# A change to a kernel

A Trainium2 kernel in Tile. Each change is traced through the code before it is run; then its result is given, and at the end why.

## The inputs

From the reference program:

~~~python
D_MODEL = 1024
BATCH = 1
SEQ = 512
DEPTH = 1
DEC_BATCH = 8
DEC_SEQ = 1
PAST_LEN = 256
PAGE_SIZE = 128
SSM_EXPAND = 2
D_INNER = SSM_EXPAND * D_MODEL
SSM_HEAD_DIM = 64
N_SSM_HEADS = D_INNER // SSM_HEAD_DIM
SSM_GROUPS = 4
SSM_STATE = 128
SSM_CONV = 4
CONV_DIM = D_INNER + 2 * SSM_GROUPS * SSM_STATE
SSD_CHUNK = 128
N_ATT_HEADS = 16
ATT_HEAD_DIM = 64
N_KV_HEADS = 4
Q_PER_KV = N_ATT_HEADS // N_KV_HEADS
ATT_WIDTH = N_ATT_HEADS * ATT_HEAD_DIM
ATT_SCALE = ATT_HEAD_DIM ** -0.5
ROPE_DIM = ATT_HEAD_DIM // 4
ROPE_THETA = 500000.0
CMP_LEN = 32
CMP_STRIDE = 16
CMP_HIDDEN = 2 * ATT_HEAD_DIM
SEL_LEN = 64
SEL_TOPK = 16
WINDOW = 512
Q_BLOCK = 128
N_KV_STREAMS = 4
N_KV_PROJ = 6
D_FF = 2816
FFN_CONV = 3
EPS = 1e-6
NEG = -1e30
BIG = 1e30
TINY = 1e-30
IN_SIZES = (D_INNER, CONV_DIM, N_SSM_HEADS, ATT_WIDTH, N_KV_PROJ * N_KV_HEADS * ATT_HEAD_DIM, 3 * N_ATT_HEADS, 2 * D_MODEL)
D_IN_PROJ = sum(IN_SIZES)
kernel_name = "hybrid_ssd_nsa_convffn_adaln_step"
~~~

The reference program's inputs, by name, type and shape:

~~~text
x_prompt: float32 [1, 512, 1024]
x_sample: float32 [8, 1, 1024]
c_prompt: float32 [1, 1024]
c_sample: float32 [8, 1024]
cache_nsa_kv: float32 [20, 128, 4, 4, 64]
page_table: int32 [8, 2]
cache_win_kv: float32 [8, 256, 2, 4, 64]
state_ssm: float32 [8, 32, 64, 128]
state_ssm_conv: float32 [8, 3, 3072]
state_ffn_conv: float32 [8, 2, 5632]
ada_w: float32 [1024, 6144]
ada_b: float32 [6144]
norm1_w: float32 [1024]
norm2_w: float32 [1024]
final_norm_w: float32 [1024]
w_in: float32 [1024, 9808]
ssm_conv_w: float32 [4, 3072]
ssm_conv_b: float32 [3072]
ssm_dt_bias: float32 [32]
ssm_A_log: float32 [32]
ssm_D: float32 [32]
ssm_norm_w: float32 [2048]
cmp_pe_k: float32 [32, 64]
cmp_w1_k: float32 [32, 64, 128]
cmp_w2_k: float32 [128, 64]
cmp_pe_v: float32 [32, 64]
cmp_w1_v: float32 [32, 64, 128]
cmp_w2_v: float32 [128, 64]
w_ssm_out: float32 [2048, 1024]
w_att_out: float32 [1024, 1024]
w_out: float32 [1024, 1024]
ffn_w_up: float32 [1024, 5632]
ffn_conv_w: float32 [3, 5632]
ffn_conv_b: float32 [5632]
ffn_w_down: float32 [2816, 1024]
~~~

## The kernel

This version passes the check below. Parts that the changes do not touch are left out, as marked.

~~~python
import numpy as np
import concourse.bacc as bacc
import concourse.bass as bass
import concourse.tile as tile
from concourse import mybir
from concourse.bass_utils import run_bass_kernel_spmd
F32 = mybir.dt.float32
F32R = mybir.dt.float32r
BF16 = mybir.dt.bfloat16
I32 = mybir.dt.int32
AF = mybir.ActivationFunctionType
ALU = mybir.AluOpType
AX = mybir.AxisListType
PSUM = bass.MemoryType.PSUM
DRAM = bass.MemoryType.DRAM
P = 128
DM = 1024
SEQ = 512
NB = 8
T = SEQ + NB
KD = DM // P
NF = 22
NPAGE = 20
PAST = 256
# ... lines 25 to 31 left out
    tiles = []
# ... lines 33 to 37 left out
    def add(name, cols):
        names.append(name)
        tiles.append(list(cols))
# ... lines 41 to 74 left out
F_CHUNKS = [(0, 8), (8, 8), (16, 6)]
# ... lines 76 to 94 left out
def layout(a):
# ... lines 96 to 112 left out
    dn = _tiled(a["ffn_w_down"])
    for i, (k0, nk) in enumerate(F_CHUNKS):
        r[f"w_dn{i}"] = np.ascontiguousarray(dn[:, :, k0:k0 + nk])
# ... lines 116 to 138 left out
    selh = np.zeros((32, 16, P), f)
    for t in range(16):
        selh[2 * t, t, :64] = 1
        selh[2 * t + 1, t, 64:] = 1
    r["selh"] = selh
# ... lines 144 to 202 left out
class Weights:
    def __init__(self, nc, pool, jobs, order, raws=3, parts=2):
        self.nc, self.pool, self.jobs, self.raws, self.parts = nc, pool, jobs, raws, parts
# ... lines 206 to 212 stand in the diff
            i = self.loaded
            src, nk, _ = self.jobs[self.order[i]]
            t = self.pool.tile([P, 1024], F32, name=f"wr{i}", tag="wr", bufs=self.raws)
            self.nc.sync.dma_start(t[:, :nk * P], src)
            self.raw[i] = t
# ... lines 218 to 229 stand in the diff
            hi = self.pool.tile([P, 1024], F32R, name=f"wh{i}", tag="wh", bufs=self.parts)
            lo = self.pool.tile([P, 1024], F32R, name=f"wl{i}", tag="wl", bufs=self.parts)
            self.nc.scalar.activation(hi[:, :n], raw[:, :n], AF.Copy)
# ... lines 233 to 238 stand in the diff
        self.ready += 1
        self.load()
    def get(self, key):
        i = self.taken
        if self.dry:
            self.order.append(key)
        assert self.order[i] == key, (self.order[i], key)
        if self.ready <= i:
            self.prepare()
        assert self.ready > i
# ... lines 249 to 256 stand in the diff
        self.order, self.plan, self.windows = order, plan, []
        self.dump = dump or (lambda name, ap: None)
        self.done = set()
        self.n = 0
    def t(self, pool, tag, shape, bufs=1, dt=F32):
        self.n += 1
        return pool.tile(list(shape), dt, name=f"{tag}_{self.n}", tag=tag, bufs=bufs)
    def ps_d(self):
        return self.t(self.ps, "d", [P, 1024], 2)
    def ps_s(self, tag="s"):
        return self.t(self.ps, tag, [P, 512], 4)
    def mm(self, out, l, r, start=True, stop=True):
        return self.nc.tensor.matmul(out, lhsT=l, rhs=r, start=start, stop=stop)
    def tt(self, out, a, b, op, eng=None):
        return (eng or self.nc.vector).tensor_tensor(out=out, in0=a, in1=b, op=op)
    def stt(self, out, a, s, b, op0, op1):
        return self.nc.vector.scalar_tensor_tensor(out=out, in0=a, scalar=s, in1=b, op0=op0, op1=op1)
    def ts(self, out, a, s1, s2=None, op0=ALU.mult, op1=None, eng=None):
        if s2 is None:
            return (eng or self.nc.vector).tensor_scalar(out=out, in0=a, scalar1=s1, scalar2=None, op0=op0)
        return (eng or self.nc.vector).tensor_scalar(out=out, in0=a, scalar1=s1, scalar2=s2, op0=op0, op1=op1)
    def act(self, out, a, func=AF.Copy, bias=None, scale=1.0, accum=None):
        kw = {}
        if bias is not None:
            kw["bias"] = bias
        if accum is not None:
            kw["accum_out"] = accum
        return self.nc.scalar.activation(out, a, func, scale=scale, **kw)
    def c(self, name, i=None, n=1):
        o, w = CONST_OFF[name]
        if i is None:
# ... lines 288 to 290 left out
    def bc(ap, axis, n):
        u = ap.unsqueeze(axis)
        s = list(u.shape)
        s[axis] = n
        return u.to_broadcast(s)
    def need(self, flag):
        while flag not in self.done:
            yield None
    def run(self, main, side=None):
# ... lines 300 to 303 left out
        alive = [main is not None, side is not None]
# ... lines 305 to 312 left out
        while any(alive):
            c = step(0) if alive[0] else 0.0
            blocked = c is None
            assert not blocked or alive[1], "the main stream waits for nothing"
            credit += (c or 0.0) * ratio
            while alive[1] and (credit > 0 or blocked or not alive[0]):
                d = step(1)
                if d is None:
                    assert alive[0] and not blocked, "both streams wait"
                    break
                credit -= d
                if blocked:
# ... lines 325 to 331 stand in the diff
            l = wh[:, k * P:k * P + m], wl[:, k * P:k * P + m]
            r = hi(k), lo(k)
            for j, (a, b) in enumerate(((0, 0), (0, 1), (1, 0))):
# ... lines 335 to 347 stand in the diff
        cp = self.cp
        self.cst = self.t(cp, "cst", [P, CONST_W])
        nc.sync.dma_start(self.cst, A["const"])
# ... lines 351 to 356 left out
    def ada(self, nb):
        d = self.ps_s()
        for kh in range(2):
            w = self.W.get(("ada", nb, kh))
            for k in range(4):
                q = k
# ... lines 363 to 369 stand in the diff
        yield 0.0
        d2 = self.ps_s()
        for i in range(2):
            self.mm(d2[:, i * 16:(i + 1) * 16], s[:, i * P:(i + 1) * P], self.c("sel9"))
        self.tt(self.mod[:, 2 * nb:2 * nb + 2, :], d2[:, 0:32].rearrange("p (a b) -> p a b", a=2),
                self.bc(self.c("ada_b", 2 * nb, 2), 2, 16), ALU.add)
        yield 400.0
    def rstd(self, src, width, out):
        self.act(out, src, AF.Ln, bias=self.c("eps"), scale=1.0 / width)
        self.act(out, out, AF.Exp, scale=-0.5)
    def colsum(self, d, src, start, stop):
        for c0, t0, n in ((OFF, 0, 512 - OFF), (512, 512 - OFF, T - 512 + OFF)):
            self.mm(d[:, c0:c0 + n], self.c("ones"), src[:, t0:t0 + n], start=start, stop=stop)
    def modulate(self, x, rstd_t, k, scale, shift, hi, lo):
        self.tt(x[:, k, :], x[:, k, :], rstd_t, ALU.mult)
    def phase_a(self):
        nc, A, cp = self.nc, self.A, self.cp
        with self.tc.tile_pool(name="pa", bufs=1) as pa:
# ... lines 388 to 390 left out
            self.W.load()
# ... lines 392 to 396 left out
            self.ts(self.sc, tn, 0.5)
# ... lines 398 to 410 left out
            def adas():
                for nb in range(8):
                    yield from self.ada(nb)
# ... lines 414 to 416 left out
            self.stt(a1, self.mod[:, 8:16, :], 1.0, self.bc(self.c("n1w"), 2, 16), ALU.add, ALU.mult)
# ... lines 418 to 420 left out
            self.h_hi = self.t(cp, "S16", [P, KD, T], 4, F32R)
            self.h_lo = self.t(cp, "S16", [P, KD, T], 4, F32R)
            for k in range(KD):
                self.ts(x[:, k, 0:SEQ], x[:, k, 0:SEQ], a1[:, k, 0:1], sh[:, k, 0:1], ALU.mult, ALU.add)
                self.act(self.h_hi[:, k, :], x[:, k, :])
                self.tt(self.h_lo[:, k, :], x[:, k, :], self.h_hi[:, k, :], ALU.subtract,
                        self.nc.gpsimd if k % 2 else None)
            self.dump("h", x)
    def setup_b(self):
        nc, A, cp, pb = self.nc, self.A, self.cp, self.pb
        self.convo = self.t(pb, "convo", [P, 24, 27])
        self.cwh = self.t(pb, "cwh", [P, 24, 4])
        self.ts(self.cwh, self.c("cw").rearrange("p (a b) -> p a b", a=24), 0.5)
        self.cbh = self.t(pb, "cbh", [P, 24])
        self.ts(self.cbh, self.c("cb"), 0.5)
# ... lines 436 to 440 left out
        g = nc.gpsimd
        for k in range(3):
            dst = self.cs_s if k == 0 else tmp
# ... lines 444 to 450 stand in the diff
        self.Y1 = self.t(cp, "S16", [P, KD, T], 4)
        self.SQ = self.t(cp, "SQ", [P, T])
        nc.gpsimd.memset(self.SQ, 0.0)
    def misc(self):
        nc, pb, cp = self.nc, self.pb, self.cp
        d = yield from self.in_tile(("misc", 0))
# ... lines 457 to 463 left out
        self.ts(ga, ga, 0.5, 0.5, ALU.mult, ALU.add)
        r = S("r")
        r = r[0:32]
        self.ts(r, x, 0.0, op0=ALU.max)
# ... lines 468 to 470 left out
        self.act(e, e, AF.Exp)
        u = S("u")
        u = u[0:32]
        self.ts(u, e, 1.0, op0=ALU.add)
# ... lines 475 to 479 left out
        self.ts(eq, u, 1.0, op0=ALU.is_equal)
        self.ts(u, u, 1.0, op0=ALU.subtract)
# ... lines 482 to 489 left out
        self.act(a, self.c("alog")[0:32], AF.Exp)
        self.ts(a, a, -1.0)
        dta = e
        self.ts(dta, dt, a)
        cs = x
        one = u
        nc.vector.memset(one, 1.0)
        for c in range(4):
            sl = slice(c * P, (c + 1) * P)
            nc.vector.tensor_tensor_scan(cs[:, sl], one[:, sl], dta[:, sl], 0.0, ALU.mult, ALU.add)
        for g in range(4):
            nc.sync.dma_start(self.dr_cs[g].rearrange("c r l -> r c l"),
                              cs[8 * g:8 * g + 8, 0:SEQ].rearrange("r (c l) -> r c l", c=4))
        yield 0.0
        ps = self.ps_s()
        ps = ps.rearrange("p (a c r) -> p a c r", a=4, c=4)
        for c in range(4):
            sl = slice(c * P, (c + 1) * P)
            nc.tensor.transpose(ps[:, 0, c, :], cs[:, sl], self.ident[0:32, 0:32])
            nc.tensor.transpose(ps[:, 1, c, :], dt[:, sl], self.ident[0:32, 0:32])
        self.ncs = self.t(pb, "ncs", [P, 4, 32])
        self.ts(self.ncs, ps[:, 0], -1.0)
# ... lines 512 to 516 left out
        self.act(sa[:, 1, :], dta[:, SEQ:T], AF.Exp)
        ps2 = self.ps_s()
        for t in range(16):
            self.mm(ps2[:, t * 16:(t + 1) * 16], self.selh[:, t, :], sa.rearrange("p a b -> p (a b)"))
# ... lines 521 to 523 left out
        ps3 = self.ps_s()
# ... lines 525 to 535 left out
        self.dump("cs", cs)
        self.done.add("dt")
        yield 500.0
    def conv_tile(self, name, i, dst):
        nc, pb = self.nc, self.pb
        d = yield from self.in_tile(name)
# ... lines 542 to 552 left out
    def z_tile(self, t, dst):
        pb = self.pb
        d = yield from self.in_tile(("z", t))
# ... lines 556 to 560 left out
    def group_in(self, g):
        pb = self.pb
        X = self.t(pb, "X", [P, 4, T], 2)
        BC = self.t(pb, "BC", [P, 2, T], 2)
        self.X[g], self.BC[g] = X, BC
        yield from self.conv_tile(("B", g), 16 + g, BC[:, 0, :])
        yield from self.conv_tile(("C", g), 20 + g, BC[:, 1, :])
        for t in range(4):
            yield from self.conv_tile(("x", 4 * g + t), 4 * g + t, X[:, t, :])
        self.done.add(("in", g))
    def group_z(self, g):
        Z = self.t(self.pb, "Z", [P, 4, T], 1)
        self.Z[g] = Z
        for t in range(4):
            yield from self.z_tile(4 * g + t, Z[:, t, :])
# ... lines 576 to 643 stand in the diff
                nc.vector.tensor_copy(Hn, pst3)
# ... lines 645 to 657 stand in the diff
        nc.sync.dma_start(self.A["o_ssmp"][g], H.rearrange("p r d -> p (r d)"))
        self.done.add(("ssd", g))
    def gate(self, g, yd, sl):
        nc, pb = self.nc, self.pb
        n = sl.stop - sl.start
        Z, Y = self.Z[g], self.Y[g]
        self.tt(yd, yd, Z[:, :, sl], ALU.mult)
        sq = self.t(pb, "sq", [P, 4, n], 1)
        self.act(sq, yd, AF.Square)
        self.tt(yd, yd, self.bc(self.c("snw", 4 * g, 4), 2, n), ALU.mult, nc.gpsimd)
        self.act(Y[:, 0, :, sl], yd)
        self.tt(Y[:, 1, :, sl], yd, Y[:, 0, :, sl], ALU.subtract)
        self.tt(sq[:, 0:2], sq[:, 0:2], sq[:, 2:4], ALU.add, nc.gpsimd)
        self.tt(sq[:, 0], sq[:, 0], sq[:, 1], ALU.add, nc.gpsimd)
        self.tt(self.SQ[:, sl], self.SQ[:, sl], sq[:, 0], ALU.add, nc.gpsimd)
    def ssm_step(self, g):
        nc, pb = self.nc, self.pb
        yield from self.need(("in", g))
        yield from self.need("dt")
        X, BC = self.X[g], self.BC[g]
        pq = self.ps_s()
        for j in range(2):
            nc.tensor.transpose(pq[0:NB, j * P:(j + 1) * P], BC[:, j, SEQ:T], self.ident)
# ... lines 681 to 689 stand in the diff
        ys = self.t(pb, "ys", [P, 4, NB], 2)
        yield 200.0
        st = {}
        def load(b):
            st[b] = self.t(pb, "st", [P, 4, P], 2)
            nc.sync.dma_start(st[b], self.A["sst"][g, b])
        load(0)
        for b in range(NB):
# ... lines 698 to 709 stand in the diff
        yd = self.t(pb, "yds", [P, 4, NB], 2)
        self.tt(yd, X[:, :, SEQ:T], self.bc(self.c("D", 4 * g, 4), 2, NB), ALU.mult, nc.gpsimd)
        self.tt(yd, yd, ys, ALU.add)
        self.gate(g, yd, slice(SEQ, T))
        self.dump(f"y{g}", self.Y[g])
        self.done.add(("ssm", g))
        yield 0.0
    def y1(self, g):
        yield from self.need(("ssm", g))
        Y = self.Y[g]
        for j in range(4):
            w = self.W.get(("so", g, j))
# ... lines 722 to 728 stand in the diff
                    self.tt(self.Y1[:, n, :], self.Y1[:, n, :], d[:, OFF:OFF + T], ALU.add)
        self.Y[g] = None
# ... lines 731 to 739 left out
    def cmp_tile(self, h):
        nc, pc = self.nc, self.pc
        d = yield from self.in_tile(("cmp", h))
# ... lines 743 to 755 left out
    def setup_c(self):
        nc, A, pc = self.nc, self.A, self.pc
        self.ropet = self.t(self.mid, "rope", [P, 2, T])
        nc.sync.dma_start(self.ropet, A["rope"])
        pg = self.t(self.mid, "page", [P, 16], dt=I32)
        nc.sync.dma_start(pg, A["page"][0].partition_broadcast(P))
        io = self.t(self.mid, "iota", [P, 16], dt=I32)
        nc.gpsimd.iota(io, [[0, 16]], base=0, channel_multiplier=1)
        self.idx = self.t(self.mid, "idx", [P, 16], dt=I32)
        self.stt(self.idx, pg, P, io, ALU.mult, ALU.add)
        mid = self.mid
        self.kc_hi = self.t(mid, "kc_hi", [P, 4, 32], dt=F32R)
        self.kc_lo = self.t(mid, "kc_lo", [P, 4, 32], dt=F32R)
        self.kc_s = self.t(mid, "kc_s", [P, 2, P])
        self.vc = self.t(mid, "vc", [P, 4, 2, P])
        nc.gpsimd.memset(self.vc, 0.0)
        self.vc_s = self.t(mid, "vc_s", [P, 4, 64])
        self.qs = self.t(mid, "qs", [P, 2, 2, P])
        nc.gpsimd.memset(self.qs, 0.0)
        self.kn = self.t(mid, "kn", [P, 2, 2, NB])
        self.vn = self.t(mid, "vn", [NB, 2, 4, 64])
# ... lines 777 to 780 left out
        nc, A, pc = self.nc, self.A, self.pc
# ... lines 782 to 792 left out
    def compress_s(self, j):
        nc, pc = self.nc, self.pc
        pb = self.ps_s(), self.ps_s()
        for half in range(2):
            w = self.W.get(("w1", j, half))
            o = pb[half].rearrange("p (h i n) -> p i h n", h=4, i=16)
            for i in range(8):
                self.mm(o, w[:, i * P:(i + 1) * P], self.KS[:, :, j, :, i:64:8], start=(i == 0), stop=(i == 7))
                yield 860.0
            self.W.drop(("w1", j, half))
        h1 = self.t(pc, "ch1", [P, 32, 16], 2)
        hs = self.t(pc, "chs", [P, 32, 16], 2)
        self.act(h1, pb[1].rearrange("p (x n) -> p x n", n=16))
        p0 = pb[0].rearrange("p (x n) -> p x n", n=16)
        nc.vector.tensor_copy(hs[:, :, 15:16], h1[:, :, 15:16])
        self.tt(hs[:, :, 0:15], p0[:, :, 0:15], h1[:, :, 1:16], ALU.add)
        self.HS[j] = hs
        yield 0.0
    def compress_p(self, j):
        nc, pc = self.nc, self.pc
        for h in range(4):
            yield from self.need(("cmp", h))
        pa = self.ps_s()
        pp = pa[:, 0:132].rearrange("p (h n) -> p h n", h=4)
        for half in range(2):
            w = self.W.get(("w1", j, half))
            for i in range(8):
                pr = half * 8 + i
                self.mm(pp, w[:, i * P:(i + 1) * P], self.KP[:, j, :, pr:pr + 257:8], start=(pr == 0), stop=(pr == 15))
                yield 220.0
            self.W.drop(("w1", j, half))
        hp = self.t(pc, "hp", [P, 2], 2)
        nc.vector.tensor_copy(hp[:, 0:1], pa[:, 32:33])
        self.ts(hp[:, 1:2], hp[:, 0:1], 0.5)
        tp = self.t(pc, "ctp", [P, 132], 1)
        up = self.t(pc, "cup", [P, 132], 1)
# ... lines 829 to 831 left out
        hs = self.HS[j]
        h1 = self.t(pc, "ch1", [P, 32, 16], 2)
        self.act(h1, hs, AF.Tanh, bias=hp[:, 1:2], scale=0.5)
        self.act(hs, hs, AF.Identity, bias=hp[:, 0:1])
# ... lines 836 to 865 left out
        nc, pc = self.nc, self.pc
# ... lines 867 to 914 left out
    def attend(self, h):
        nc, pc = self.nc, self.pc
# ... lines 917 to 982 left out
        def values(j, c, br):
            po = state[j]
# ... lines 985 to 990 left out
        for i in range(len(steps) + 2):
# ... lines 992 to 1004 left out
            if i >= 2:
                s = steps[i - 2]
                if s[3] == 1:
                    values(*s[:3])
                    cost += 264 * (s[1] + 1)
                    if s[1] == 3 and s[2] == 1:
                        po = state.pop(s[0])
# ... lines 1012 to 1017 left out
    def sample_attend(self):
        nc, A, pc = self.nc, self.A, self.pc
# ... lines 1020 to 1039 left out
        order = [(br, b) for br in range(2) for b in (0, 2, 4, 6, 1, 3, 5, 7)]
        PT = {}
        pss = [self.ps_s(), self.ps_s()]
        nxt = load_k(order[0][1], order[0][0])
        for i, (br, b) in enumerate(order):
            t = nxt
            if i + 1 < len(order):
                nxt = load_k(order[i + 1][1], order[i + 1][0])
# ... lines 1048 to 1062 left out
        for br in range(2):
            i = 0
            for c in range(2):
                for par in range(2):
                    self.mm(pcs[:, P + 8 * br:P + 8 * br + 8], self.qs[:, par, c, :], self.kn[:, br, c, :],
# ... lines 1068 to 1070 left out
        W = PAST + NB
        sm = self.t(pc, "ssm", [P, 3, 4])
        S = []
        for br in range(2):
            s = self.t(pc, "Q", [P, W], 8)
            self.act(s[:, 0:PAST], pss[br][:, 0:PAST])
            self.tt(s[:, PAST:W], pcs[:, P + 8 * br:P + 8 * br + 8], self.c("ms_new"), ALU.add)
            S.append((s, W))
# ... lines 1079 to 1081 left out
        for i, (s, n) in enumerate(S):
            nc.vector.tensor_reduce(sm[:, i, 0:1], s, AX.X, ALU.max, negate=True)
            self.act(s, s, AF.Exp, bias=sm[:, i, 0:1], accum=sm[:, i, 1:2])
            nc.vector.reciprocal(sm[:, i, 2:3], sm[:, i, 1:2])
            br = (1, 2, 0)[i]
            self.ts(s, s, sm[:, i, 2:3], self.gates_s[:, br:br + 1], ALU.mult, ALU.mult)
# ... lines 1088 to 1091 left out
        for br in range(2):
            s = S[br][0]
            p = self.ps_s()
            for k in range(2):
                nc.tensor.transpose(p[:, k * P:(k + 1) * P], s[:, k * P:(k + 1) * P], self.ident)
            nc.tensor.transpose(p[0:NB, 256:384], s[:, PAST:W], self.ident)
# ... lines 1098 to 1106 left out
        p = self.ps_s()
# ... lines 1108 to 1111 left out
        po = self.ps_s()
        self.mm(po[:, 0:256], tc_, self.vc_s.rearrange("p h d -> p (h d)"), True, False)
        for br in range(2):
            self.mm(po[:, 0:256], TR[br][1], self.vn[:, br].rearrange("p h d -> p (h d)"), False, False)
        nxt = load_v(order[0][1], order[0][0])
        for i, (br, b) in enumerate(order):
            v = nxt
            if i + 1 < len(order):
                nxt = load_v(order[i + 1][1], order[i + 1][0])
            par, qd = b % 2, b // 2
            for k in range(2):
                self.mm(po[32 * qd:32 * qd + 32, 0:256], TR[br][0][par][:, k, 32 * qd:32 * qd + 32], v[:, k, :],
# ... lines 1124 to 1126 left out
        self.tt(o, po[:, 0:256].rearrange("p (h d) -> p h d", h=4), self.bc(self.c("kvsel"), 2, 64), ALU.mult)
        y = self.t(pc, "sy", [P, 64])
        nc.vector.tensor_reduce(y, o.rearrange("p h d -> p d h"), AX.X, ALU.add)
        yield 0.0
        pt = self.ps_s()
        nc.tensor.transpose(pt[0:64, 0:P], y, self.ident)
        v = pt[0:64, 0:P].rearrange("p (b j q) -> p q j b", b=NB, q=2)
        for q in range(2):
            a = slice(64 * q, 64 * q + 64)
            self.act(self.att_hi[a, :, SEQ:T], v[:, q])
            self.tt(self.att_lo[a, :, SEQ:T], v[:, q], self.att_hi[a, :, SEQ:T], ALU.subtract)
        self.done.add("sample")
        yield 100.0
    def gate1(self, ns):
        for n in ns:
            d = yield from self.in_tile(("g1", n))
# ... lines 1143 to 1146 left out
    def gate2(self):
        g = self.t(self.pc, "K", [P, 4, T], 2)
        self.G2 = [g[:, n, :] for n in range(4)] + [self.t(self.pc, "Q", [P, T], 8) for n in range(4)]
        for n in range(KD):
            d = yield from self.in_tile(("g2", n))
# ... lines 1152 to 1157 left out
    def merge(self):
        nc, pc = self.nc, self.pc
        yield from self.need("sample")
        for h in range(4):
            yield from self.need(("attend", h))
# ... lines 1163 to 1169 stand in the diff
            b = self.t(pc, "R", [P, T], 2)
            self.stt(b, self.G2[n], 1.0, d[:, OFF:OFF + T], ALU.add, ALU.mult)
            self.tt(b, b, self.Y1[:, n, :], ALU.add)
            self.act(m_hi[:, n, :], b)
            self.tt(m_lo[:, n, :], b, m_hi[:, n, :], ALU.subtract)
        self.m_hi, self.m_lo = m_hi, m_lo
    def resid(self, x, n, d, gt, sq):
# ... lines 1177 to 1182 left out
        if sq is None:
# ... lines 1184 to 1193 left out
    def out_proj(self):
        g1 = self.t(self.pe, "g1h", [P, KD, 16])
        self.ts(g1, self.mod[:, 16:24, :], 0.5)
# ... lines 1197 to 1203 stand in the diff
        self.m_hi = self.m_lo = None
        d = self.ps_d()
        self.colsum(d, self.sq2, True, True)
# ... lines 1207 to 1209 left out
        self.stt(a, self.mod[:, 32:40, :], 1.0, self.bc(self.c("n2w"), 2, 16), ALU.add, ALU.mult)
        sh = self.mod[:, 24:32, :]
        self.h_hi = self.t(self.cp, "S16", [P, KD, T], 4, F32R)
        self.h_lo = self.t(self.cp, "S16", [P, KD, T], 4, F32R)
        for k in range(KD):
            v = self.t(pe, "e2", [P, T], 4)
            self.tt(v, self.x2[:, k, :], r, ALU.mult)
            self.ts(v[:, 0:SEQ], v[:, 0:SEQ], a[:, k, 0:1], sh[:, k, 0:1], ALU.mult, ALU.add)
            self.tt(v[:, SEQ:T], v[:, SEQ:T], a[:, k, 1:9], ALU.mult)
            self.tt(v[:, SEQ:T], v[:, SEQ:T], sh[:, k, 1:9], ALU.add)
            self.act(self.h_hi[:, k, :], v)
            self.tt(self.h_lo[:, k, :], v, self.h_hi[:, k, :], ALU.subtract, nc.gpsimd if k % 2 else None)
    def setup_f(self):
        nc, A, pf = self.nc, self.A, self.pf
        self.ffno = self.t(pf, "ffno", [P, 44, 18])
        fst = self.t(pf, "fst", [P, 44, 2, NB])
# ... lines 1226 to 1228 left out
        self.fw = self.t(pf, "fww", [P, 44, 3])
        fw = self.c("fw").rearrange("p (a b) -> p a b", a=44)
        self.ts(self.fw[:, 0:NF], fw[:, 0:NF], 0.5)
        nc.vector.tensor_copy(self.fw[:, NF:], fw[:, NF:])
        self.fbias = self.t(pf, "fbb", [P, 44])
        self.ts(self.fbias[:, 0:NF], self.c("fb", 0, NF), 0.5)
        nc.vector.tensor_copy(self.fbias[:, NF:], self.c("fb", NF, NF))
        self.fs = self.t(pf, "fs", [P, 44, NB])
        tmp = self.t(pf, "f2", [P, 44, NB], 5)
        self.tt(self.fs, fst[:, :, 0, :], self.bc(self.fw[:, :, 0], 2, NB), ALU.mult, g)
        self.tt(tmp, fst[:, :, 1, :], self.bc(self.fw[:, :, 1], 2, NB), ALU.mult, g)
        self.tt(self.fs, self.fs, tmp, ALU.add, g)
# ... lines 1241 to 1247 stand in the diff
        for k in (1, 0):
            s = 2 - k
            self.stt(a[:, s:SEQ], d[:, OFF:OFF + SEQ - s], self.fw[:, i, k:k + 1], a[:, s:SEQ], ALU.mult, ALU.add)
        self.tt(a[:, SEQ:T], a[:, SEQ:T], self.fs[:, i, :], ALU.add)
        return a
    def ffn_up(self, ci):
        pf, nc = self.pf, self.nc
        k0, nk = F_CHUNKS[ci]
        if ci % 2 == 0:
            fh = self.t(self.cp, "S16", [P, KD, T], 4, F32R)
            fl = self.t(self.cp, "S16", [P, KD, T], 4, F32R)
        else:
            fh = self.t(self.mid2, "M16", [P, KD, T], 1, F32R)
            fl = self.t(self.pe, "M16", [P, KD, T], 1, F32R)
        self.F[ci] = (fh, fl)
        for i in range(nk):
            a = yield from self.up_tile(k0 + i)
            th = self.t(pf, "f2", [P, T], 5)
            self.act(th, a, AF.Tanh)
            self.stt(a, th, 1.0, a, ALU.add, ALU.mult)
            b = yield from self.up_tile(NF + k0 + i)
            self.tt(a, a, b, ALU.mult)
            self.act(fh[:, i, :], a)
            self.tt(fl[:, i, :], a, fh[:, i, :], ALU.subtract)
    def ffn_down(self, ci):
        k0, nk = F_CHUNKS[ci]
        fh, fl = self.F[ci]
        g2 = self.mod[:, 40:48, :]
# ... lines 1276 to 1282 stand in the diff
        nc, pe = self.nc, self.pe
        d = self.ps_d()
        self.colsum(d, self.sq2, True, True)
# ... lines 1286 to 1291 left out
    def jobs(self):
        A = self.A
# ... lines 1294 to 1299 left out
        for g in range(4):
            for j in range(4):
                J["so", g, j] = A["w_so"][g, j].rearrange("p i k n -> p (i k n)"), 8, True
# ... lines 1303 to 1305 left out
        for key, nm, n in (("ao", "w_ao", KD), ("out", "w_out", KD), ("up", "w_up", 2 * NF)):
            for i in range(n):
                J[key, i] = A[nm][i].rearrange("p k n -> p (k n)"), KD, True
        for ci, (k0, nk) in enumerate(F_CHUNKS):
            for n in range(KD):
                J["dn", ci, n] = A[f"w_dn{ci}"][n].rearrange("p k n -> p (k n)"), nk, True
        return J
    def emit(self):
        nc, tc, A = self.nc, self.tc, self.A
        self.X, self.BC, self.Z, self.Y, self.Q, self.K, self.V, self.F, self.HS = ({} for _ in range(9))
        def seq(*gens):
            for g in gens:
                yield from g
        def mix(*gens):
            acc = [[0.0, i, g] for i, g in enumerate(gens)]
            while acc:
                acc.sort(key=lambda v: v[:2])
                for v in list(acc):
# ... lines 1324 to 1328 left out
                    if c is not None:
# ... lines 1330 to 1333 left out
                    yield None
        with tc.tile_pool(name="cp", bufs=1) as self.cp, tc.tile_pool(name="ps", bufs=1, space=PSUM) as self.ps, \
                tc.tile_pool(name="dr", bufs=1, space=DRAM) as self.dr:
# ... lines 1337 to 1343 stand in the diff
                    return seq(*[self.ada(nb) for nb in range(a, b)])
                def scan(g):
                    return mix(self.ssd(g), self.ssm_step(g))
                self.run(seq(self.misc(), self.group_in(0)), ada(8, 11))
                nc.sync.dma_start(A["o_wins"], A["win_rows"][:, 1:PAST, :])
                self.run(seq(self.group_z(0), self.group_in(1)), mix(scan(0), ada(11, 15)))
                self.run(seq(self.group_z(1), self.y1(0), self.group_in(2)), mix(scan(1), ada(15, 19)))
# ... lines 1351 to 1366 stand in the diff
                        self.run(seq(self.head_in(1), self.gate1(range(0, 2))), self.attend(0))
                        self.run(seq(self.head_in(2), self.gate1(range(2, 4))), self.attend(1))
# ... lines 1369 to 1381 stand in the diff
                                self.run(self.ffn_down(ci))
                            nc.sync.dma_start(A["o_ffn"], self.ffno)
                            self.final()
def _program(nc, shapes, dump=None, order=None, plan=None):
    A = {}
    for n, (s, d) in shapes.items():
        A[n] = nc.dram_tensor(n, s, mybir.dt.from_np(np.dtype(d)), kind="ExternalInput").ap()
    for n, s in OUT_SPEC.items():
        A[n] = nc.dram_tensor(n, s, F32, kind="ExternalOutput").ap()
    with tile.TileContext(nc) as tc:
        with tc.manual_schedule():
            e = Emit(nc, tc, A, dump and dump(nc), order, plan)
            e.emit()
    return e.W.order, e.windows
def build(nc, shapes, dump=None):
    def scratch():
        return bacc.Bacc("TRN2", target_bir_lowering=False, num_devices=1)
    _, plan = _program(scratch(), shapes)
    order, _ = _program(scratch(), shapes, plan=plan)
    _program(nc, shapes, dump, order, plan)
# ... lines 1402 to 1407 left out
~~~

## The check

Each version is built for the chip and then run in the instruction-level simulator with its race detector on. The run must end, and the outputs must be finite and agree with the reference within bounds. A version can fail by a data race, a semaphore race, a deadlock, NaN or inf, wrong values, a read of memory that it has not written, or a refusal by the build. The simulator fills memory that was never written with NaN and refuses most reads of bytes that still belong to an earlier tile. Tile gives a tile its slot at its first write; tiles of one tag take their slots in the order in which the code first writes them, while other ready work may be reordered; a deadlock over slots is found when the kernel is built. The race detector takes semaphore waits and drains, with what follows from them, as order. Queue order serves between TensorE's matmuls and transposes, except in the row-tile case below; on another engine it does not order a compute instruction's write after an earlier compute instruction's read, whatever the distance. It also counts as data races, when nothing orders them, two engines on one PSUM bank and 32-partition quadrant, reads included; two matmuls from different row tiles of one tiling mode into one bank and quadrant; and two Pool instructions in which different Q7 cores both read or both write the same 16 partitions, the cores being counted from each operand's start partition. A wait on an engine's compute instruction covers its earlier compute instructions. Most reads of SBUF or PSUM bytes last written under another tensor's name are refused, padding included.

## Change 1, to the kernel above

~~~diff
--- before.py
+++ after.py
@@ -206,7 +206,7 @@
         self.dry = order is None
         self.order = [] if self.dry else order
         self.loaded, self.ready, self.taken = 0, 0, 0
-        self.raw, self.out = {}, {}
+        self.raw, self.out, self.live = {}, {}, set()
         self.lo_engines = [nc.vector, nc.gpsimd]
     def load(self):
         while self.loaded < len(self.order) and len(self.raw) < self.raws:
@@ -218,12 +218,12 @@
             self.loaded += 1
     def prepare(self):
         i = self.ready
-        if i >= len(self.order) or i - self.taken >= self.parts - 1:
+        if i >= len(self.order):
             return
         self.load()
-        if i not in self.raw:
+        _, nk, split = self.jobs[self.order[i]]
+        if i not in self.raw or (split and len(self.live) >= self.parts):
             return
-        _, nk, split = self.jobs[self.order[i]]
         raw = self.raw[i]
         if split:
             n = nk * P
@@ -233,6 +233,7 @@
             eng = self.lo_engines[i % len(self.lo_engines)]
             eng.tensor_tensor(out=lo[:, :n], in0=raw[:, :n], in1=hi[:, :n], op=ALU.subtract)
             self.out[i] = (hi, lo)
+            self.live.add(self.order[i])
             del self.raw[i]
         else:
             self.out[i] = raw
@@ -249,8 +250,10 @@
         self.taken += 1
         return self.out.pop(i)
     def drop(self, key):
+        self.live.discard(key)
         for i in [i for i in self.raw if i < self.taken and self.order[i] == key]:
             del self.raw[i]
+        self.prepare()
 class Emit:
     def __init__(self, nc, tc, A, dump=None, order=None, plan=None):
         self.nc, self.tc, self.A = nc, tc, A
@@ -325,7 +328,7 @@
                     break
             credit = max(credit, -20000.0)
         self.windows.append(total[1] / total[0] if total[0] else 1.0)
-    def dense(self, w, nk, hi, lo, m=P):
+    def dense(self, key, w, nk, hi, lo, m=P):
         wh, wl = w
         d = self.ps_d()
         for k in range(nk):
@@ -335,13 +338,13 @@
                 for c0, t0, n in ((OFF, 0, 512 - OFF), (512, 512 - OFF, T - 512 + OFF)):
                     self.mm(d[:m, c0:c0 + n], l[a], r[b][:, t0:t0 + n], start=(k == 0 and j == 0),
                             stop=(k == nk - 1 and j == 2))
-            if k == nk // 2:
-                self.W.prepare()
+            if k == nk - 1 and key is not None:
+                self.W.drop(key)
             yield 665.0
         return d
     def in_tile(self, name):
         w = self.W.get(name)
-        d = yield from self.dense(w, KD, lambda k: self.h_hi[:, k, :], lambda k: self.h_lo[:, k, :])
+        d = yield from self.dense(name, w, KD, lambda k: self.h_hi[:, k, :], lambda k: self.h_lo[:, k, :])
         return d
     def setup(self):
         nc, A = self.nc, self.A
@@ -363,7 +366,6 @@
                 self.mm(d[32 * q:32 * q + 32, 0:256], self.sc[:, 4 * kh + k, :], w[:, k * 256:(k + 1) * 256],
                         start=(kh == 0), stop=(kh == 1))
             self.W.drop(("ada", nb, kh))
-            self.W.prepare()
             yield 520.0
         s = self.t(self.cp, "adas", [P, 256], 1)
         self.act(s, d[:, 0:256])
@@ -444,7 +446,7 @@
             self.tt(dst, cst[:, :, k, :], self.bc(self.cwh[:, :, k], 2, NB), ALU.mult, g)
             if k:
                 self.tt(self.cs_s, self.cs_s, tmp, ALU.add, g)
-        self.selh = self.t(pb, "bcb", [32, 16, P])
+        self.selh = self.t(pb, "X", [32, 16, P], 2)
         nc.sync.dma_start(self.selh, A["selh"])
         self.dr_cs = self.t(self.dr, "dr_cs", [4, 4, 8, P])
         self.dr_bc = self.t(self.dr, "dr_bc", [4, NB, 2, P])
@@ -576,68 +578,63 @@
         self.done.add(("z", g))
     def ssd(self, g):
         nc, pb = self.nc, self.pb
-        yield from self.need(("in", g))
         yield from self.need("dt")
-        X, B, C = self.X[g], self.BC[g][:, 0, :], self.BC[g][:, 1, :]
         hs = slice(8 * g, 8 * g + 8)
-        def load_cs(c):
-            t = self.t(pb, "csb", [P, 8, P], 1)
-            nc.sync.dma_start(t, self.dr_cs[g, c].rearrange("r l -> (r l)").partition_broadcast(P)
-                              .rearrange("p (r l) -> p r l", r=8))
-            return t
-        nxt = load_cs(0)
-        H = None
-        for c in range(4):
+        cs, ex, prep = {}, {}, {}
+        def load(c):
+            cs[c] = self.t(pb, "csb", [P, 8, P], 1)
+            nc.sync.dma_start(cs[c].rearrange("p r l -> p (r l)"),
+                              self.dr_cs[g, c].rearrange("r l -> (r l)").partition_broadcast(P))
+        def ahead(c):
             sl = slice(c * P, (c + 1) * P)
-            csb = nxt
-            E = [self.t(pb, "E", [P, 4, P], 3) for _ in range(2)]
-            for r in range(8):
-                self.ts(E[r // 4][:, r % 4, :], csb[:, r, :], self.ncs[:, c, 8 * g + r:8 * g + r + 1], 0.0, ALU.add, ALU.min)
-            for i in range(2):
-                self.act(E[i], E[i], AF.Exp)
+            csb = cs.pop(c)
             if c:
-                CE = [self.t(pb, "CE", [P, 4, P], 2) for _ in range(2)]
-                for i in range(2):
-                    self.act(CE[i], csb[:, 4 * i:4 * i + 4, :], AF.Exp)
-            dd = self.t(pb, "dd", [P, 2, 8], 2)
-            self.tt(dd[:, 0, :], csb[:, :, P - 1], self.ncs[:, c, hs], ALU.add, nc.gpsimd)
-            self.act(dd[:, 0, :], dd[:, 0, :], AF.Exp)
-            self.act(dd[:, 1, :], csb[:, :, P - 1], AF.Exp)
-            if c < 3:
-                nxt = load_cs(c + 1)
+                ex[c] = self.t(pb, "csx", [P, 4, P], 2)
+                for q in range(2):
+                    nc.sync.dma_start(ex[c][64 * q:64 * q + 64],
+                                      self.dr_cs[g, c].rearrange("(t q) l -> q t l", q=2)[q].partition_broadcast(64))
             px = self.ps_s()
             for t in range(4):
                 nc.tensor.transpose(px[:, t * P:(t + 1) * P], X[:, t, sl], self.ident)
             pq = self.ps_s()
             nc.tensor.transpose(pq[:, 0:P], B[:, sl], self.ident)
             self.mm(pq[:, P:2 * P], B[:, sl], C[:, sl])
+            dd = self.t(pb, "dd", [P, 2, 8], 2)
+            self.tt(dd[:, 0, :], csb[:, :, P - 1], self.ncs[:, c, hs], ALU.add, nc.gpsimd)
+            self.act(dd[:, 0, :], dd[:, 0, :], AF.Exp)
+            self.act(dd[:, 1, :], csb[:, :, P - 1], AF.Exp)
+            E = [self.t(pb, "E", [P, 4, P], 4) for _ in range(2)]
+            for i in range(2):
+                for r in range(4 * i, 4 * i + 4):
+                    self.ts(E[i][:, r % 4, :], csb[:, r, :], self.ncs[:, c, 8 * g + r:8 * g + r + 1], 0.0, ALU.add, ALU.min)
+                self.act(E[i], E[i], AF.Exp)
+            if c < 3:
+                load(c + 1)
             xdt = self.t(pb, "xdt", [P, 8, 64], 2)
             self.tt(xdt, px.rearrange("p (r d) -> p r d", r=8), self.bc(self.dtT[:, c, hs], 2, 64), ALU.mult)
             bt = self.t(pb, "bt", [P, P], 2)
             self.act(bt, pq[:, 0:P])
             cbm = self.t(pb, "cbm", [P, P], 1)
             self.tt(cbm, pq[:, P:2 * P], self.c("tri"), ALU.mult)
-            xdd = self.t(pb, "xdd", [P, 8, 64], 1)
+            xdd = self.t(pb, "xdd", [P, 8, 64], 2)
             self.tt(xdd, xdt, self.bc(dd[:, 0, :], 2, 64), ALU.mult, nc.gpsimd)
             for i in range(2):
                 self.tt(E[i], E[i], self.bc(cbm, 1, 4), ALU.mult)
-                if c:
-                    self.tt(CE[i], CE[i], self.bc(C[:, sl], 1, 4), ALU.mult, nc.gpsimd)
-            yield 4000.0
+            prep[c] = E, dd, xdt, xdd, bt
+        load(0)
+        yield from self.need(("in", g))
+        X, B, C = self.X[g], self.BC[g][:, 0, :], self.BC[g][:, 1, :]
+        ahead(0)
+        yield 4000.0
+        H = None
+        for c in range(4):
+            sl = slice(c * P, (c + 1) * P)
+            if c < 3:
+                ahead(c + 1)
+                yield 4000.0
+            E, dd, xdt, xdd, bt = prep.pop(c)
             pst = self.ps_s()
             self.mm(pst, bt, xdd.rearrange("p r d -> p (r d)"))
-            yield 1500.0
-            py = self.ps_s()
-            py = py.rearrange("p (t l) -> p t l", t=4)
-            for t in range(4):
-                for q in range(2):
-                    r = 2 * t + q
-                    self.mm(py[64 * q:64 * q + 64, t, :], xdt[:, r, :], E[r // 4][:, r % 4, :], stop=(c == 0))
-                if c:
-                    for q in range(2):
-                        r = 2 * t + q
-                        self.mm(py[64 * q:64 * q + 64, t, :], H[:, r, :], CE[r // 4][:, r % 4, :], start=False)
-                yield 800.0 if c else 400.0
             Hn = self.t(pb, "H", [P, 8, 64], 2)
             pst3 = pst.rearrange("p (r d) -> p r d", r=8)
             if c == 0:
@@ -645,13 +642,31 @@
             else:
                 self.tt(Hn, H, self.bc(dd[:, 1, :], 2, 64), ALU.mult, nc.gpsimd)
                 self.tt(Hn, Hn, pst3, ALU.add)
+            yield 1000.0
+            py = self.ps_s()
+            py = py.rearrange("p (t l) -> p t l", t=4)
+            if c:
+                self.act(ex[c], ex[c], AF.Exp)
+                po = self.ps_s()
+                po = po.rearrange("p (t l) -> p t l", t=4)
+            for t in range(4):
+                for q in range(2):
+                    r = 2 * t + q
+                    self.mm(py[64 * q:64 * q + 64, t, :], xdt[:, r, :], E[r // 4][:, r % 4, :])
+                if c:
+                    self.mm(po[:, t, :], H[:, 2 * t:2 * t + 2, :].rearrange("p r d -> p (r d)"), C[:, sl])
+                yield 500.0
             H = Hn
             if c == 0:
                 yield from self.need(("z", g))
                 yield from self.need(("yfree", g))
                 self.Y[g] = self.t(self.cp, "S16", [P, 2, 4, T], 4, F32R)
-            yd = self.t(pb, "yd", [P, 4, P], 1)
+            yd = self.t(pb, "yd", [P, 4, P], 2)
             self.tt(yd, X[:, :, sl], self.bc(self.c("D", 4 * g, 4), 2, P), ALU.mult, nc.gpsimd)
+            if c:
+                e = ex.pop(c)
+                self.tt(e, e, po, ALU.mult)
+                self.tt(yd, yd, e, ALU.add, nc.gpsimd)
             self.tt(yd, yd, py, ALU.add)
             self.gate(g, yd, sl)
             yield 2000.0
@@ -681,9 +696,12 @@
         b8 = self.t(pb, "b8", [NB, 2, P], 1)
         nc.vector.tensor_copy(b8, pq[0:NB, 0:2 * P].rearrange("p (j n) -> p j n", j=2))
         nc.sync.dma_start(self.dr_bc[g], b8)
-        bcb = self.t(pb, "bcb", [P, NB, 2, P], 1)
-        nc.sync.dma_start(bcb.rearrange("p b j n -> p (b j n)"),
-                          self.dr_bc[g].rearrange("b j n -> (b j n)").partition_broadcast(P))
+        def load_bc(i):
+            t = self.t(pb, "bcb", [P, 2, 2, P], 2)
+            nc.sync.dma_start(t.rearrange("p b j n -> p (b j n)"),
+                              self.dr_bc[g, 2 * i:2 * i + 2].rearrange("b j n -> (b j n)").partition_broadcast(P))
+            return t
+        bcn = load_bc(0)
         xd = self.t(pb, "xd", [P, 4, NB], 2)
         ts = slice(4 * g, 4 * g + 4)
         self.tt(xd, X[:, :, SEQ:T], self.dts[:, ts, 0, :], ALU.mult, nc.gpsimd)
@@ -698,12 +716,16 @@
             if b + 1 < NB:
                 load(b + 1)
             s = st.pop(b)
+            if b % 2 == 0:
+                bcb = bcn
+                if b < NB - 2:
+                    bcn = load_bc(b // 2 + 1)
             o = self.t(pb, "so", [P, 4, P], 1)
             self.tt(s, s, self.bc(self.dts[:, ts, 1, b], 2, P), ALU.mult, nc.gpsimd)
-            self.tt(o, self.bc(xd[:, :, b], 2, P), self.bc(bcb[:, b, 0, :], 1, 4), ALU.mult)
+            self.tt(o, self.bc(xd[:, :, b], 2, P), self.bc(bcb[:, b % 2, 0, :], 1, 4), ALU.mult)
             self.tt(s, s, o, ALU.add)
             nc.sync.dma_start(self.A["o_ssms"][g, b], s)
-            self.tt(o, s, self.bc(bcb[:, b, 1, :], 1, 4), ALU.mult, nc.gpsimd)
+            self.tt(o, s, self.bc(bcb[:, b % 2, 1, :], 1, 4), ALU.mult, nc.gpsimd)
             nc.vector.tensor_reduce(ys[:, :, b], o, AX.X, ALU.add)
             yield 3500.0
         yield from self.need(("ssd", g))
@@ -722,7 +744,7 @@
             for i in range(2):
                 n = 2 * j + i
                 ww = tuple(v[:, i * 512:(i + 1) * 512] for v in w)
-                d = yield from self.dense(ww, 4, lambda k: Y[:, 0, k, :], lambda k: Y[:, 1, k, :])
+                d = yield from self.dense(("so", g, j) if i else None, ww, 4, lambda k: Y[:, 0, k, :], lambda k: Y[:, 1, k, :])
                 if g == 0:
                     self.act(self.Y1[:, n, :], d[:, OFF:OFF + T])
                 else:
@@ -1163,7 +1185,7 @@
         m_hi = m_lo = None
         for n in range(KD):
             w = self.W.get(("ao", n))
-            d = yield from self.dense(w, KD, lambda k: self.att_hi[:, k, :], lambda k: self.att_lo[:, k, :])
+            d = yield from self.dense(("ao", n), w, KD, lambda k: self.att_hi[:, k, :], lambda k: self.att_lo[:, k, :])
             if n == 0:
                 m_hi = self.t(self.cp, "S16", [P, KD, T], 4, F32R)
                 m_lo = self.t(self.cp, "S16", [P, KD, T], 4, F32R)
@@ -1197,7 +1219,7 @@
         self.sq2 = self.t(self.pe, "sq2", [P, T])
         for n in range(KD):
             w = self.W.get(("out", n))
-            d = yield from self.dense(w, KD, lambda k: self.m_hi[:, k, :], lambda k: self.m_lo[:, k, :])
+            d = yield from self.dense(("out", n), w, KD, lambda k: self.m_hi[:, k, :], lambda k: self.m_lo[:, k, :])
             self.resid(self.x2, n, d, g1, self.sq2)
     def norm2(self):
         nc, pe = self.nc, self.pe
@@ -1241,7 +1263,7 @@
     def up_tile(self, i):
         nc, pf = self.nc, self.pf
         w = self.W.get(("up", i))
-        d = yield from self.dense(w, KD, lambda k: self.h_hi[:, k, :], lambda k: self.h_lo[:, k, :])
+        d = yield from self.dense(("up", i), w, KD, lambda k: self.h_hi[:, k, :], lambda k: self.h_lo[:, k, :])
         nc.vector.tensor_copy(self.ffno[:, i, 8:18], d[:, OFF + 510:OFF + T])
         a = self.t(pf, "f2", [P, T], 5)
         self.act(a, d[:, OFF:OFF + T], AF.Identity, bias=self.fbias[:, i:i + 1], scale=self.fw[:, i, 2:3])
@@ -1276,7 +1298,7 @@
         last = ci == len(F_CHUNKS) - 1
         for n in range(KD):
             w = self.W.get(("dn", ci, n))
-            d = yield from self.dense(w, nk, lambda k: fh[:, k, :], lambda k: fl[:, k, :])
+            d = yield from self.dense(("dn", ci, n), w, nk, lambda k: fh[:, k, :], lambda k: fl[:, k, :])
             self.resid(self.x2, n, d, g2, self.sq2 if last else None)
         self.F[ci] = None
     def final(self):
@@ -1337,7 +1359,7 @@
             self.W = Weights(nc, self.cp, self.jobs(), self.order)
             self.setup()
             self.phase_a()
-            with tc.tile_pool(name="pb", bufs=1) as self.pb:
+            with tc.tile_pool(name="pb", bufs=1, reuse_waits="tile") as self.pb:
                 self.setup_b()
                 self.done.add(("yfree", 0))
                 def ada(a, b):
@@ -1351,16 +1373,16 @@
                 self.run(seq(self.group_z(2), self.y1(1), self.group_in(3)), mix(scan(2), ada(19, 23)))
                 self.run(seq(self.group_z(3), self.y1(2)), mix(scan(3), ada(23, 24)))
                 nc.sync.dma_start(A["o_conv"], self.convo)
-            with tc.tile_pool(name="mid", bufs=1) as self.mid:
-                with tc.tile_pool(name="pc0", bufs=1) as self.pc:
+            with tc.tile_pool(name="mid", bufs=1, reuse_waits="tile") as self.mid:
+                with tc.tile_pool(name="pc0", bufs=1, reuse_waits="tile") as self.pc:
                     self.setup_c()
                     self.setup_cmp()
                     self.run(seq(*[self.cmp_tile(h) for h in range(4)], self.y1(3)),
                              seq(self.compress_s(0), self.compress_s(1), self.compress_p(0), self.compress_p(1)))
                     self.ssm_rstd()
                     self.dump("Y1", self.Y1)
-                with tc.tile_pool(name="mid2", bufs=1) as self.mid2:
-                    with tc.tile_pool(name="pc1", bufs=1) as self.pc:
+                with tc.tile_pool(name="mid2", bufs=1, reuse_waits="tile") as self.mid2:
+                    with tc.tile_pool(name="pc1", bufs=1, reuse_waits="tile") as self.pc:
                         self.att_hi = self.t(self.cp, "S16", [P, KD, T], 4, F32R)
                         self.att_lo = self.t(self.mid2, "M16", [P, KD, T], 1, F32R)
                         self.run(self.head_in(0))
@@ -1369,13 +1391,13 @@
                         self.run(seq(self.head_in(3), self.gate1(range(4, 6))), self.attend(2))
                         self.run(seq(self.gate1(range(6, 8)), self.gate2()), seq(self.attend(3), self.sample_attend()))
                         self.run(self.merge())
-                    with tc.tile_pool(name="pe", bufs=1) as self.pe:
+                    with tc.tile_pool(name="pe", bufs=1, reuse_waits="tile") as self.pe:
                         self.x2 = self.t(self.pe, "x2", [P, KD, T])
                         nc.sync.dma_start(self.x2, A["xT"])
                         self.run(self.out_proj())
                         self.norm2()
                         self.dump("x2", self.x2)
-                        with tc.tile_pool(name="pf", bufs=1) as self.pf:
+                        with tc.tile_pool(name="pf", bufs=1, reuse_waits="tile") as self.pf:
                             self.setup_f()
                             for ci in range(len(F_CHUNKS)):
                                 self.run(self.ffn_up(ci))
~~~

### Trace

1. Hunks in order. `Weights` gains `live`. `prepare` drops its one-ahead limit and refuses a split job when `len(self.live) >= self.parts`. `drop` discards the key and calls `prepare`. `dense` takes a key and drops at `k == nk - 1`, replacing `prepare` at `nk // 2`. `ada` loses its own `prepare`. `selh` moves from tag `bcb` to tag `X`. `ssd` is rewritten: `ahead(c + 1)` runs before the use of chunk c, `csx` replaces `CE`, a PSUM tile `po` appears, and E has 4 buffers, xdd and yd 2. In `ssm_step`, `bcb` becomes `[P, 2, 2, P]` with 2 buffers. All `dense` callers pass keys. Seven pools get `reuse_waits="tile"`.

2. Can `get` meet its assertion? `ready` never falls behind `taken`, so the bad case is `ready == i`. Then nothing is prepared ahead, and `live` holds only split weights taken and not dropped. Every printed split consumer is in the main stream: `in_tile`, `y1`, `merge`, `out_proj`, `up_tile`, `ffn_down`. Each drops before its generator returns, so `live` is empty at its next `get`. A side-stream `ada` or `w1` job is used as a plain raw tile, and the `split and` clause does not stop it. `raw` then holds at most one taken unsplit tile out of 3, so `load` can bring i in. The assertion holds. In the dry pass `drop` finds `i >= len(self.order)` and returns.

3. Do wh and wl slots run out? Trip: A is taken, `live={A}`. At A's last k all its matmuls are emitted, then `drop(A)` empties `live` and `prepare` writes B. If a side drop already prepared B, `live={A,B}`, and C waits for a drop. At most 2 undropped pairs exist for 2 slots. The new pair's first write comes after the last reader of the slot's old pair in emission order, so it can wait only on earlier instructions.

4. `y1` uses one weight twice. The key is `("so", g, j) if i else None`: i=0 passes None and `key is not None` blocks the drop; i=1 drops at k=3 of nk=4, after the last matmuls. In `ffn_down` nk=6 the drop is at k=5. `w1` keys occur twice in the order, but they are not in `live`, and the raw filter `i < self.taken` spares an untaken copy.

5. `selh` in tag X: 16·128·4 = 8192 bytes against X's 4·520·4 = 8320, so the slot size is unchanged. X order: selh, X[0], X[1], X[2], X[3]. `misc` reads selh and ends before `group_in(0)` in the same `seq`; X[0] takes the second slot and X[1] comes a run later. X[2] follows the run that completed `scan(0)`. No slot is asked for while an unwritten reader remains.

6. `ssd` slots, first trip. `load(0)` writes csb0. `ahead(0)` reads it for dd and E, then `load(1)` is emitted after those reads, which suits one buffer. At c=0 `ahead(1)` pops csb1, fills ex[1] and emits `load(2)`. Middle trip c=1: `ahead(2)` makes E, dd, xdt, xdd, bt of chunk 2 while chunk 1's are pending: 4 E tiles for 4 buffers, two each of the rest for 2. ex[1] and ex[2] fill csx. Trip c=2: `ahead(3)` takes chunk 1's slots, all its readers emitted, ex[1] popped; `if c < 3` stops a load(4). Trip c=3: no ahead, prep[3] popped. cbm with one buffer lives only inside `ahead`.

7. The H pair. At c, Hn takes the slot of H from two chunks back, whose last readers were the `po` matmuls of trip c-1. The old H is read by `po` after Hn is written, but in the other slot. `H = Hn` comes after the t loop. So `po` sees the incoming state. Trip c=0 has no H read, and trip 3 ends with the state that goes to `o_ssmp`.

8. PSUM count. Tag `s` has 4 banks and `d` 2·2, eight in all. In `ahead`, px and pq are consumed without a yield. pst is used up before `yield 1000.0`. Only py and po cross yields: two, the same number as pst and py before. `ada` holds d, and `ssm_step`'s printed pq is read into b8 before `yield 200.0`: 2+1+1 = 4 at worst. Could that deadlock? Every slot taken has its release already emitted.

9. Accumulation flags. py matmuls are now single groups with start and stop true, outputs at partitions 64q, disjoint columns per t. The po matmuls write 128 columns each, all with start. A start clears written-bits of the bank but not data, as the Trainium skill says in its PSUM page, and nothing later accumulates onto them. All matmuls take K=128 from partition 0, so no two row tiles meet. VectorE reads py and po in separate instructions, one PSUM input each.

10. Is the arithmetic equal? Before: H times (exp(cs_r)·C). Now: `po[64q+d, t, l]` = sum over n of H[n, 2t+q, d]·C[n, l], since the lhsT is heads 2t and 2t+1 flattened. ex on partitions 64q..64q+63 holds row 2t+q of dr_cs by `"(t q) l -> q t l"`, `[q]`. The exp factor does not depend on n, so it moves outside the sum. cs sums negative steps, so exp stays at most 1. GpSimd adds SBUF operands only, yd and e; the PSUM reads are on VectorE.

11. Are ex's bytes written? Two DMAs cover 64 partitions each of `[64,4,128]`, all 128 before `act(ex[c], ex[c], AF.Exp)`. The source is 2-D, `[4,128]` with row step 256, last dim contiguous; a source may be broadcast. dr_cs was written in `misc`, before the flag "dt". Closure names X, B, C are bound before `ahead(0)`.

12. `bcb`: b=0 uses part 0 and loads part 1; b=2 uses 1 and loads 2 into part 0's slot, whose readers at b=0,1 are emitted; b=4 loads 3; b=6 loads none. Row `b % 2` of rows 2i, 2i+1 is row b. dr_bc[g] is written before `load_bc(0)`.

13. Streams. `ssd` now prepares chunk 1 before waiting for `("z", g)` and `("yfree", g)`, but the printed main stream needs none of the tags held. Where `yfree` beyond 0 is set is left out; the wait itself is unchanged.

14. Space in pb: E +2 KiB, xdd +2, yd +2, csx replaces CE at 4, bcb 8 becomes 4. Net +2 KiB; the total cannot be formed, as several tiles are left out.

15. `reuse_waits="tile"` changes how a pool opened over closed pools' bytes waits. By name it narrows waits to the tiles overlapped, leaving those waits in place; no printed line shows a missing one.

16. Weighing: no certain fault was found. Remaining doubt lies in the pool option, the 2 KiB of growth and the 2-D broadcast source. The riskiest new access is the late read of the old H by `po` with Hn already written, closed by the 2-buffer tag and `H = Hn` after the loop. The forecast is a pass.

Verdict before the run: it passes the check (chance of passing: 81 in 100).

### Result

The version passed the check.

## Why change 1 passed

A near version deadlocked:

~~~text
DeadlockException: Deadlock detected!
Tile csx_189_1585 (needed by I-1586, InstDMACopy from kernel.py::591) is waiting for a slot of tag 'csx' of pool 'pb' (bufs=2); all of that tag's slots are held by csx_113_972, csx_156_1307.
If the tiles on a line above must be live at the same time, raise bufs= for their tag or give some of them another tag.
  line 1428, in kernel: build(nc, {n: (a.shape, a.dtype) for n, a in arrays.items()})
  line 1422, in build: _, plan = _program(scratch(), shapes)
  line 1414, in _program: with tile.TileContext(nc) as tc:
~~~

From that version to this one:

~~~diff
--- before.py
+++ after.py
@@ -586,4 +586,7 @@
             nc.sync.dma_start(cs[c].rearrange("p r l -> p (r l)"),
                               self.dr_cs[g, c].rearrange("r l -> (r l)").partition_broadcast(P))
+        def ahead(c):
+            sl = slice(c * P, (c + 1) * P)
+            csb = cs.pop(c)
             if c:
                 ex[c] = self.t(pb, "csx", [P, 4, P], 2)
@@ -591,7 +594,4 @@
                     nc.sync.dma_start(ex[c][64 * q:64 * q + 64],
                                       self.dr_cs[g, c].rearrange("(t q) l -> q t l", q=2)[q].partition_broadcast(64))
-        def ahead(c):
-            sl = slice(c * P, (c + 1) * P)
-            csb = cs.pop(c)
             px = self.ps_s()
             for t in range(4):
@@ -609,6 +609,4 @@
                     self.ts(E[i][:, r % 4, :], csb[:, r, :], self.ncs[:, c, 8 * g + r:8 * g + r + 1], 0.0, ALU.add, ALU.min)
                 self.act(E[i], E[i], AF.Exp)
-            if c:
-                self.act(ex[c], ex[c], AF.Exp)
             if c < 3:
                 load(c + 1)
@@ -649,4 +647,5 @@
             py = py.rearrange("p (t l) -> p t l", t=4)
             if c:
+                self.act(ex[c], ex[c], AF.Exp)
                 po = self.ps_s()
                 po = po.rearrange("p (t l) -> p t l", t=4)
~~~

The tightest place is the two-buffer tag `csx` in `ssd`. `ex[c]` is filled early and last read late in trip c, by `self.tt(yd, yd, e, ALU.add, nc.gpsimd)`. Here the tile is created and filled inside `ahead(c)`. Trip 1 starts with `ahead(2)`, so csx 1 and 2 are held. Trip 1 then reads and pops csx 1, and only trip 2's `ahead(3)` fills a third tile, in the slot that is now free.

The near version filled it in the `load` function instead, one chunk earlier. Its `ahead(0)` called `load(1)`, trip 0's `ahead(1)` called `load(2)`, and trip 1's `ahead(2)` called `load(3)`. That third fill came before trip 1's multiply and add had been written. Its DMA waits for a slot whose release depends on later code. The message says this: `csx_189_1585` waits while `csx_113_972` and `csx_156_1307` hold both slots of `bufs=2`. They are likely the tiles of chunks 3, 1 and 2. The rule comes from the message and the slot order in the check.

Moving `self.act(ex[c], ex[c], AF.Exp)` does not shorten the hold, since the later multiply and add read the tile either way. The move of the tile's fill, its first write, is what matters. `csb`, with one buffer, may stay in `load`, because `ahead` finishes reading it before `load(c + 1)`.

The trace in hindsight. The forecast was right. Step 6 decided it: it counted ex[1] and ex[2] as filling `csx` and placed `ahead(3)` after ex[1] was popped, which is exactly the margin that the near version lost. Step 16 ranked the old H read as the riskiest access; the near run points to `csx` instead, which step 6 had already closed. Step 15 rested on a guess about `reuse_waits="tile"`, and steps 13 and 14 left `yfree` and the space total to left-out lines. The pass settles, for the simulator and the build, the pool option, the 2 KiB of growth and the broadcast source; none was run on a chip.

To carry over. When a software pipeline prepares chunk c+1 before chunk c is consumed, count for each tag the tiles first written before the oldest one's last reader is emitted, and check that a prefetch nested in the preparation does not run one chunk further than `bufs` allows.
